# A change to a kernel

A Trainium2 kernel in raw Bass. Each change is traced through the code before it is run; then its result is given, and at the end why.

## The inputs

From the reference program:

~~~python
D_MODEL = 1024
BATCH = 1
SEQ = 256
DEPTH = 1
MIX_WIDTH = D_MODEL
HEAD_DIM = 64
ATTN_WIDTH = MIX_WIDTH // 2
N_Q_HEADS = ATTN_WIDTH // HEAD_DIM
N_KV_HEADS = 2
KV_GROUP = N_Q_HEADS // N_KV_HEADS
KV_WIDTH = N_KV_HEADS * HEAD_DIM
WINDOW = 128
ATTN_BLOCK = 128
LRU_WIDTH = MIX_WIDTH - ATTN_WIDTH
LRU_BLOCKS = 8
LRU_BLOCK_W = LRU_WIDTH // LRU_BLOCKS
CONV_WIDTH = 4
LRU_C = 8.0
IN_SPLITS = [ATTN_WIDTH, ATTN_WIDTH + KV_WIDTH, ATTN_WIDTH + 2 * KV_WIDTH, ATTN_WIDTH + 2 * KV_WIDTH + LRU_WIDTH]
IN_COLS = ATTN_WIDTH + 2 * KV_WIDTH + 2 * LRU_WIDTH
N_EXPERTS = 32
TOP_K = 4
D_EXPERT = D_MODEL
SWIGLU_LIMIT = 7.0
SWIGLU_ALPHA = 1.702
MOE_BLOCK = 256
EPS = 1e-6
DEPTH_2 = 2
GRID_W = 64
ROPE_THETA = 10000.0
Q_BLOCK = 128
MLA_HEADS = 8
MLA_Q_LORA = 256
MLA_KV_LORA = 128
MLA_NOPE = 64
MLA_ROPE = 32
MLA_V = 64
MLA_QK = MLA_NOPE + MLA_ROPE
GQA_HEADS = 8
GQA_KV_HEADS = 2
GQA_HEAD_DIM = 64
POOL_WINDOWS = (2, 4, 8, 16)
POOL_GROUPS = 4
POOL_GROUP = 128
CONV_W = 3
def setup_inputs(seed=0):
    out = dict(first_inputs(seed))
    for name, value in second_inputs(seed + 1).items():
        if name != "x":
            out[name + "_2"] = value
    return out
def setup_inputs(seed=0):
    import zlib
    import numpy as np
    out = dict(_drawn_inputs(seed))
    spreads = {}
    factors = {'b_rg_a': 8.0,
     'b_rg_x': 8.0,
     'sinks': 8.0,
     'b_router': 3.63,
     'b_gu': 6.686,
     'b_down': 8.0,
     'mla_q_norm_g_2': 6.686,
     'mla_q_head_g_2': 7.095,
     'mla_k_head_g_2': 6.75,
     'gqa_q_head_g_2': 8.0,
     'gqa_k_head_g_2': 8.0,
     'ffn_conv_b_2': 5.591}
    for name, (base, spread) in spreads.items():
        noise = np.random.default_rng([zlib.crc32(name.encode()), seed]).standard_normal(out[name].shape)
        drawn = base * np.exp(spread * noise) if base else spread * noise
        out[name] = __import__('jax').numpy.asarray(drawn.astype(out[name].dtype))
    for name, factor in factors.items():
        out[name] = (out[name] * factor).astype(out[name].dtype)
    return out
~~~

## The kernel

This version passes the check below. Parts that the changes do not touch are left out, as marked.

~~~python
from contextlib import ExitStack
import numpy as np
import concourse.bass as bass
from concourse import mybir
F32 = mybir.dt.float32
F32R = mybir.dt.float32r
I32 = mybir.dt.int32
U32 = mybir.dt.uint32
ALU = mybir.AluOpType
ACT = mybir.ActivationFunctionType
AX = mybir.AxisListType
P = 128
# ... lines 13 to 18 left out
NH = 8
# ... lines 20 to 22 left out
MQ = 96
# ... lines 24 to 62 left out
class Fills:
    def __init__(self, order, nbanks, first=0):
        self.order = [(x[0], x[1], x[2] if len(x) > 2 else first + n % nbanks) for n, x in enumerate(order)]
        self.index = {name: n for n, (name, _, _) in enumerate(self.order)}
        self.count = {"act": 0, "dve": 0}
        self.drain, self.prior, last = [], [], {}
        for n, (_, who, bank) in enumerate(self.order):
# ... lines 70 to 73 left out
    def bank(self, name):
        return self.order[self.index[name]][2]
    def full(self, name):
        return self.index[name] + 1
# ... lines 78 to 155 left out
VEC2 = {"attn_norm": 8, "q_norm": 2, "kv_norm": 1, "q_head": 1, "k_head": 1, "gq_head": 1, "gk_head": 1,
# ... lines 157 to 163 left out
def build(nc, dram, out, stop=None):
# ... lines 165 to 173 left out
    with ctx:
# ... lines 175 to 196 left out
        def v2(name, i=None):
            o, w = V2[name]
            return vec2[:, o:o + w] if i is None else vec2[:, o + i:o + i + 1]
# ... lines 200 to 228 left out
        layer = [("w_lat", 8 * 416), ("w_gq0", 8 * 256), ("w_gq1", 8 * 256), ("w_po0", 8 * 256),
                 ("w_gkv", 8 * 384), ("w_po1", 8 * 256), ("ga0", 8 * 256), ("ga1", 8 * 256), ("w_uq", 2 * 768), ("w_ukv", 1024), ("ga2", 8 * 256),
                 ("pool_w", 4 * P)] + [(f"ga{n}", 8 * 256) for n in range(3, NG - NI)] \
# ... lines 232 to 235 left out
        LAY_LAST = {"w_lat": "ckv", "w_gq0": "gq0", "w_gkv": "gk",
                    "w_uq": "uq3", "w_ukv": "uv1", "pool_w": "pl1", "up0": "up1"}
# ... lines 238 to 349 left out
        sg_full, sg_ready = signal("sg_full", R), signal("sg_ready", R)
        y_full, y_ready = signal("y_full", R), signal("y_ready", R)
        combined = signal("combined", R)
        pick_ready, pickg_ready = signal("pick_ready", 1), signal("pickg_ready", 1)
        bias_split, bias_ready, sel_ready = signal("bias_split"), signal("bias_ready"), signal("sel_ready", 1)
        e_chain = signal("expert_dve_chain", 3 * R)
        fin_chain = signal("final_dve_chain")
        x2_ready = signal("x2_ready")
        fin_full = signal("fin_full")
        xin_ready = signal("xin_ready")
        take = Carve(spare=True)
        L = {}
        tail = Carve()
        tail.areas[0][1] = HEAP - 3 * DT * T - 96
        assert tail.areas[0][1] >= SPLIT - (RING - LRING)
        take.areas[0][2] = tail.areas[0][1]
        L["sq"], L["rs"], L["mk"] = tail(NH, T), tail(NH, T), tail(NH, T)
        L["stat"], L["rq"] = tail(3, 8), tail(4, 2 * NH)
        xgain = L["mk"]
        xg2_end = SPLIT - (RING - LRING)
        xgain2 = heap[:, xg2_end - DT * T:xg2_end].rearrange("p (a b) -> p a b", a=DT)
        gu_at = V1["b_gu"][0]
        c2 = vec1[:, gu_at:gu_at + T]
        gain0 = vec1[:, gu_at + T + DT * (NL + 1):gu_at + T + DT * (NL + 2)]
        gains = vec1[:, gu_at + T:gu_at + T + DT * (NL + 1)].rearrange("p (l k) -> p l k", k=DT)
        L["cq"], L["ckv"], L["krope"] = take(2, T), take(T), take(T)
        L["gq"], L["gk"], L["gv"] = take(4, T), take(2, T), take(TT, P)
        L["pool"] = take(4, T + 2 * PAD)
        L["sumA"], L["sumB"] = take(T + 2 * PAD), take(T + 2 * PAD)
        L["mq"], L["mv"] = take(NH, T), take(TT, 512)
        L["gates"] = take(24, T)
        turned_at = [take(4, T) for _ in range(3)][0:2]
        turned_g = L["gates"][:, 20:24, :], L["gates"][:, 14:16, :]
        turned_k = L["rs"]
        rgk = L["rq"][:, 3, :].rearrange("p (a b) -> p a b", a=TT)[:, :, 0:4]
        o_hi = [h_hi[:, 0:4, :], h_hi[:, 4:8, :], f_hi[:, 4:8, :]]
        o_lo = [h_lo[:, 0:4, :], h_lo[:, 4:8, :], f_hi[:, 8:12, :]]
        merged_hi, merged_lo = f_hi[:, 12:20, :], f_lo[:, 0:8, :]
        L["p"] = L["rs"].rearrange("p a b -> p (a b)")[:, 0:3 * 512].rearrange("p (a b) -> p a b", a=3)
        L["pT"] = L["sq"].rearrange("p a b -> p (a b)").rearrange("p (a b) -> p a b", a=4)
        L["h"] = L["mq"]
        summed = L["sq"], L["mk"]
        h_full = L["mk"]
        ff_t = L["rs"][:, 4:8, :]
        conv_t = L["mk"]
        silu_t = L["sq"]
        up_t = [L["sq"][:, 4:6, :], L["sq"][:, 6:8, :]]
        heads = [f"m{h}" for h in range(NH)] + [f"g{h}" for h in range(NH)]
        order = [("ss1", "dve"), ("cq", "dve"), ("ckv", "dve"), ("gq0", "dve"), ("gq1", "dve"), ("po0", "act"),
# ... lines 399 to 407 stand in the diff
        for i in range(2 * NH + 3):
            if i < 2 * NH:
                order.append((f"s_{att[i]}", "act"))
            if 2 <= i < 2 * NH + 2:
                order.append((f"t_{att[i - 2]}", "act"))
            if i < 4:
                order.append((f"ga{i + 8}", "act"))
            if i >= 4 and i % 2 == 0:
                order.append((f"o_{att[i - 4]}", "dve"))
        order += [(f"br{2 * h + r}{b}", "dve") for h in range(2) for b in BR for r in range(2)]
        order += [(f"wo{i}", "dve") for i in range(4)] + [("ss2", "dve")]
        order += [(f"up{f}", "dve") for f in range(FT)] + [(f"dn{i}", "dve", b) for i, b in enumerate(DOWN_BANKS)]
        LF = Fills(order, 8)
        assert len({LF.bank(x) for x in ("dn0", "dn1", "dn2", "dn3", "up20", "up21")}) == 6
        assert LF.bank("ss1") != LF.bank("dn3") and LF.bank("cq") not in [LF.bank(f"dn{i}") for i in (1, 2, 3)]
        lay_full = signal("lay_full", len(order))
        lay_drained = {"act": signal("lay_drained_act", LF.count["act"]),
                       "dve": signal("lay_drained_dve", LF.count["dve"])}
        l_dchain = signal("layer_dve_chain", LCH["dve"])
        l_pchain = signal("layer_pool_chain", LCH["pool"])
        S = {name: signal(f"l_{name}", per) for name, per in {
            "vecs": 1, "sq1": 4, "var1": 1, "std1": 2, "xg": 2 * DT, "h1": 7, "lsq": 1, "lvar": 1, "lstd": 1, "lat": 1,
            "gsq": 1, "gvar": 1, "gstd": 1, "rope_g": 1, "qvar": 1, "qstd": 1,
            "ksq": 1, "kvar": 1, "kstd": 1, "rope_m": 3, "krope": 1, "mixed": 1,
            "swapped_g": 8 * 16, "swapped_q": 4 * 16, "swapped_k": 2 * 16,
            "nmax": 2 * NH, "fold": 2, "pnorm": 2 * NH, "merged": 4, "sq2": 4, "var2": 1, "std2": 1,
            "h2": 2, "vals": FT, "conv": FT, "silu": FT, "ffact": FT,
            "hfull": 2, "hhi": 16, "whi": NW + FT + 10, "wlo": NW + FT + 10, "wused": 8, "fhi": FT, "flo": FT}.items()}
        def unit(n):
            if n < FT:
                src = piece(lay_stream, f"up{n // 2}", 8, 2)[:, :, :, P * (n % 2):P * (n % 2 + 1)]
                name, src = f"up{n // 2}", src.rearrange("p k g n -> p (k g) n")
            else:
                i, c = divmod(n - FT, 3)
                name = f"down{i}{c}"
                src = piece(lay_stream, name, min(DN_K, FT - DN_K * c))
            shape = src.shape
            hi, lo = (x[:, n % 2, 0:shape[1] * shape[2]].rearrange("p (a b) -> p a b", a=shape[1]) for x in (w_hi, w_lo))
            before = n - 2
            if before < 2:
                free = (lay_full, LF.full("wo3"))
            elif before < FT:
                free = (lay_full, LF.full(f"up{before}"))
            else:
                i, c = divmod(before - FT, 3)
                free = (lay_full, LF.full(f"dn{i}")) if c == 2 else (S["wused"], 2 * i + c + 1)
            return name, src, hi, lo, free
        def early_unit(n):
            name, rows = (FIRST[n], DT) if n < NI else (f"ga{n - NI}", DT) if n < NG else (f"br{BR[(n - NG) % 3]}{(n - NG) // 3}", 4) if n < NG + NB else \
# ... lines 457 to 459 left out
        def used(name):
# ... lines 461 to 464 left out
            if name.startswith("ga"):
# ... lines 466 to 473 left out
        def partners(eng, pairs, half, first, last, done):
            for dst, src in pairs:
                for lo in range(first, last, 2 * half):
                    for a, b in ((lo, lo + half), (lo + half, lo)):
                        eng.dma_start(dst[a:a + half], src[b:b + half]).then_inc(done.sem, 16)
# ... lines 479 to 492 left out
        def _(sp):
# ... lines 494 to 573 left out
            def load_layer(l, names, before):
# ... lines 575 to 578 left out
                for name in names:
# ... lines 580 to 622 left out
                    elif name.startswith("ga"):
# ... lines 624 to 657 left out
        def _(pe):
# ... lines 659 to 1074 left out
            for l in range(NL):
                def lay(name):
                    return opened(LF, lay_drained, name, l)
                def arrived(name):
                    pe.wait_ge(*lay_in.here(name, l))
                def tiles(name, w, cols, x, nk=DT, parts=P):
                    b = halves(lay(name), parts)
# ... lines 1082 to 1085 left out
                def squares(name, ones, x, groups, parts=P):
                    b = halves(lay(name), parts)
# ... lines 1088 to 1090 left out
                def done(sig, n=1):
                    pe.wait_ge(S[sig].sem, S[sig].at(n, l))
# ... lines 1093 to 1102 left out
                def split_tile(out, w, cols, x, nk, first=False):
                    hi, lo = w
                    for k in range(nk):
                        if first and k % 4 == 0:
                            done("h1", 2 + k // 4)
# ... lines 1108 to 1112 left out
                def by_unit(name, n):
                    done("wlo", n + 1)
                    b = halves(lay(name))
# ... lines 1116 to 1118 left out
                def gates(n):
                    by_unit(f"ga{n}", NI + n)
# ... lines 1121 to 1123 left out
                ss1 = lay("ss1")
                b = halves(lay("cq"))
                for k in range(DT):
                    done("xg", k + 1)
# ... lines 1128 to 1130 left out
                    if k == DT - 3:
                        if l == 0:
                            final_squares()
                        done("sq1", 4)
                        done("fold", 1)
# ... lines 1136 to 1138 left out
                b = halves(lay("ckv"))
# ... lines 1140 to 1145 left out
                by_unit("po0", 1)
                arrived("w_gkv")
                w = piece(lay_stream, "w_gkv", 8)
                done("h1")
                b = halves(lay("gv"))
                for a in range(2):
                    last = product(b[:, a, 0:P], lambda k: L["h"][:, k, P * a:P * (a + 1)],
                                   lambda k: w[:, k, 256:384], DT)
                last.then_inc(lay_full.sem, 1)
                by_unit("gk", 2)
                by_unit("po1", 3)
                done("lsq")
                squares("sslat", const("ones"), L["sq"], [(0, 2), (2, 1)])
                done("gsq")
                def by_query(name, slots, rows, sums, n):
                    b = lay(name)
                    for t in range(TT):
                        for i in range(slots):
                            o = NH * t + n * i
                            last = mm(b[:, o:o + n], rows(i)[:, P * t:P * (t + 1)], sums, start=True, stop=True)
                    last.then_inc(lay_full.sem, 1)
                by_query("ssgq", 4, lambda i: L["sq"][:, 3 + i, :], const("pair").rearrange("p (a b) -> p a b", a=2)[:, :, 0], 2)
                by_query("ssgk", 2, lambda i: L["gates"][:, i, :], const("pair").rearrange("p (a b) -> p a b", a=2)[:, :, 0], 2)
                gates(0)
                def to_rows(bank, column, parts):
                    for a in range(2):
                        for t in range(TT):
                            last = nc.tensor.transpose(bank[0:parts, T * a + P * t:T * a + P * (t + 1)],
                                                       column(a, t).to_broadcast([P, parts]), ident)
                    last.then_inc(lay_full.sem, 1)
                done("gstd")
                to_rows(lay("rgk"), lambda a, t: L["rq"][:, 3, NH * t + 2 * a:NH * t + 2 * a + 1], P)
                gates(1)
                done("lat")
                arrived("w_uq")
                w = piece(lay_stream, "w_uq", 2)
                for i in range(4):
                    tiles(f"uq{i}", w, 2 * MQ * i, lambda k: L["cq"][:, k, :], 2, MQ)
                arrived("w_ukv")
                w = piece(lay_stream, "w_ukv", 8)
                for i in range(4):
                    b = halves(lay(f"uk{i}"))
                    for a in range(2):
                        last = mm(b[0:HD, a, :], w[:, 2 * i + a, 0:HD], L["ckv"], start=True, stop=True)
                    last.then_inc(lay_full.sem, 1)
                for t in range(TT):
                    b = lay(f"uv{t}")
                    mm(b[:, :].rearrange("p (a b) -> p a b", a=NH), L["ckv"][:, P * t:P * (t + 1)], w[:, :, HD:P],
# ... lines 1194 to 1205 stand in the diff
                for i in range(2):
                    b = halves(lay(f"pl{i}"))
                    for a in range(2):
# ... lines 1209 to 1215 stand in the diff
                    if i < 2 * NH:
                        if i == 0:
                            done("rope_g")
                        if i == NH:
                            done("rope_m", 3)
                        name = att[i]
                        n = int(name[1])
                        b = halves(lay(f"s_{name}"))
                        if name[0] == "m":
                            q, k = L["mq"][0:MQ, n, :], L["mk"][0:MQ, n, :]
                        else:
                            r = slice(HD * (n % 2), HD * (n % 2) + HD)
                            q, k = L["gq"][r, n // 2, :], L["gk"][r, n // 4, :]
                        for a in range(2):
                            last = mm(b[:, a, :], q[:, P * a:P * (a + 1)], k, start=True, stop=True)
                        last.then_inc(lay_full.sem, 1)
                    if 2 <= i < 2 * NH + 2:
                        done("pnorm", i - 1)
                        b = lay(f"t_{att[i - 2]}")
                        pr = L["p"][:, (i - 2) % 3, :].rearrange("p (a b) -> p a b", a=2)
                        for st in range(2):
                            for a in range(2):
                                last = nc.tensor.transpose(b[:, T * st + P * a:T * st + P * (a + 1)],
                                                           pr[:, a, P * st:P * (st + 1)], ident)
                        last.then_inc(lay_full.sem, 1)
                    if i < 4:
                        gates(i + 8)
                    if i == 2 * NH:
                        pe.wait_ge(lay_drained["dve"].sem, lay_drained["dve"].at(LF.drain[LF.index["pl1"]][1], l))
                        done("wlo", NG + 1)
                        pooled = [None, None]
                    if 2 * NH <= i < 2 * NH + 2:
                        r = i - 2 * NH
                        pooled[r] = halves(lay(f"br{r}{BR[0]}"))
                        for a in range(2):
                            split_steps(pooled[r][:, a, :], early_unit(NG)[2:], 2 * P * r + P * a, (o_hi[2], o_lo[2]),
                                        range(3 if a else 4), 4)
                    if i >= 4 and i % 2 == 0:
                        b = lay(f"o_{att[i - 4]}")
                        for g in (i - 4, i - 3):
                            drained_act(f"t_{att[g]}")
                            n = int(att[g][1])
                            r = slice(HD * (n % 2), HD * (n % 2) + HD)
                            for st in range(2):
                                v = L["mv"][:, st, HD * n:HD * (n + 1)] if att[g][0] == "m" else \
                                    L["gv"][:, st, HD * (n // 4):HD * (n // 4 + 1)]
                                last = mm(b[r, 0:T], v, L["pT"][:, g % 4, T * st:T * (st + 1)],
                                          start=st == 0, stop=st == 1)
# ... lines 1264 to 1267 left out
                for n in range(1, NB):
                    done("wlo", NG + n + 1)
# ... lines 1270 to 1273 left out
                    for r in range(2):
                        b = halves(lay(f"br{2 * (n // 3) + r}{br}"))
# ... lines 1276 to 1278 left out
                for i in range(4):
                    done("wlo", NG + NB + i + 1)
                    b = halves(lay(f"wo{i}"))
                    _, _, hi, lo = early_unit(NG + NB + i)
                    for k in range(DT):
                        if i == 0 and k % 2 == 0:
                            done("h1", 3 + k // 2 + 1)
# ... lines 1286 to 1292 left out
                def plain(b, f, ks):
                    w = piece(lay_stream, "up0", 8, 2)
                    for k in ks:
                        if f == 0:
                            done("xg", DT + k + 1)
# ... lines 1298 to 1301 left out
                ss2 = lay("ss2")
                b = halves(lay("up0"))
                plain(b, 0, range(4))
                done("fold", 2)
                mm(ss2[:, 0:T], const("ones"), L["sq"][:, 0, :], start=True, stop=False)
                done("sq2", 4)
# ... lines 1308 to 1311 left out
                plain(halves(lay("up1")), 1, range(DT)).then_inc(lay_full.sem, 1)
                for f in range(2, FT):
                    done("wlo", NW + f - 1)
                    _, _, hi, lo, _ = unit(f)
                    b = halves(lay(f"up{f}"))
                    for g in range(2):
                        for k in range(DT):
                            if f == 2 and g == 0 and k % 4 == 0:
                                done("h2", k // 4 + 1)
# ... lines 1321 to 1325 left out
                for i in range(4):
                    b = halves(lay(f"dn{i}"))
                    for c in range(3):
                        if i == 0:
                            done("flo", min(DN_K * (c + 1), FT))
                        done("wlo", NW + FT + 3 * i + c - 1)
# ... lines 1332 to 1342 left out
        def _(act):
            f = nc.scalar.activation
            def full(name):
                act.wait_ge(mix_full.sem, MIXFILLS.full(name))
                return psum[MIXFILLS.bank(name)]
# ... lines 1348 to 1508 left out
            for l in range(NL):
                def full(name):
                    act.wait_ge(lay_full.sem, lay_full.at(LF.full(name), l))
                    return psum[LF.bank(name)]
# ... lines 1513 to 1520 left out
                def two(b):
                    return b.rearrange("p (a b) -> p a b", a=2)
# ... lines 1523 to 1526 left out
                def gates(n):
                    o = 8 * (n % 3) + 2 * (n // 3)
                    out_of(f"ga{n}", L["gates"][:, o:o + 2, :], func=ACT.Tanh, scale=0.5)
                    lead(NI + n + 2)
                def out_dve(name):
                    act.wait_ge(lay_drained["dve"].sem, lay_drained["dve"].at(LF.drain[LF.index[name]][1], l))
                ready("vecs")
                lead(0)
                f(L["rs"][:, 1, :], c2, ACT.Sqrt).then_inc(S["std1"].sem, 1)
                ready("var1")
                f(L["rs"][:, 0, :], L["rs"][:, 0, :], ACT.Sqrt).then_inc(S["std1"].sem, 1)
                lead(1)
                out_dve("ckv")
                f(L["sq"][:, 0:2, :], L["cq"], ACT.Square)
                f(L["sq"][:, 2, :], L["ckv"], ACT.Square).then_inc(S["lsq"].sem, 1)
                ready("h1")
                for i in range(2):
                    f(h_hi[:, 4 * i:4 * i + 4, :], L["h"][:, 4 * i:4 * i + 4, :], ACT.Copy).then_inc(S["hhi"].sem, 1)
                full("gq1")
                lead(2)
                out_of("po0", L["pool"][:, 0:2, PAD:PAD + T])
                lead(3)
                out_of("gv", L["gv"], lambda b: two(b)[:, :, 0:P])
                full("gk")
                lead(4)
                out_dve("gk")
                f(L["sq"][:, 3:7, :], L["gq"], ACT.Square)
                f(L["gates"][:, 0:2, :], L["gk"], ACT.Square).then_inc(S["gsq"].sem, 1)
                out_of("po1", L["pool"][:, 2:4, PAD:PAD + T])
                lead(5)
                ready("lvar")
                f(L["rs"][:, 0:2, :], L["rs"][:, 0:2, :], ACT.Sqrt).then_inc(S["lstd"].sem, 1)
                ready("gvar")
                f(L["rq"][:, 1, :], L["rq"][:, 1, :], ACT.Sqrt, scale=1.0 / HD)
                f(rgk, rgk, ACT.Sqrt).then_inc(S["gstd"].sem, 1)
                gates(0)
                gates(1)
                for i in range(4):
                    b = two(full(f"uq{i}"))[0:MQ]
                    f(L["mq"][0:MQ, 2 * i:2 * i + 2, :], b, ACT.Identity, scale=v2("q_head", 0)[0:MQ])
                    f(L["sq"][0:MQ, 2 * i:2 * i + 2, :], b, ACT.Square).then_inc(lay_drained["act"].sem, 1)
                own("uq3")
                partners(act, [(turned_at[n], L["mq"][:, 4 * n:4 * n + 4, :]) for n in range(2)], 16, 64, MQ, S["swapped_q"])
                for i in range(4):
                    out_of(f"uk{i}", L["mk"][0:HD, 2 * i:2 * i + 2, :], lambda b: two(b)[0:HD])
                f(L["mk"][64:96, :, :], L["krope"][64:96, :].unsqueeze(1).to_broadcast([32, NH, T]), ACT.Copy) \
                    .then_inc(S["krope"].sem, 1)
                for t in range(TT):
                    out_of(f"uv{t}", L["mv"][:, t, :], lambda b: b)
                full("ssq")
                ready("krope")
                own("uk3")
# ... lines 1579 to 1589 stand in the diff
                gates(6)
                out_dve("rk3")
                partners(act, [(turned_k, L["mk"])], 16, 64, MQ, S["swapped_k"])
                gates(7)
                for i in range(2 * NH + 3):
                    if i < 2 * NH:
                        b = two(full(f"s_{att[i]}"))
                        ready("nmax", i + 1)
                        scale = two(L["rq"][:, 0 if att[i][0] == "m" else 1, :])[:, :, int(att[i][1])]
                        st = L["stat"][:, i % 3, :]
                        pr = two(L["p"][:, i % 3, :])
                        f(pr[:, 0, :], b[:, 0, :], ACT.Exp, scale=scale[:, 0:1], bias=st[:, 2:3], accum_out=st[:, 4:5])
                        f(pr[:, 1, :], b[:, 1, :], ACT.Exp, scale=scale[:, 1:2], bias=st[:, 3:4], accum_out=st[:, 5:6]) \
                            .then_inc(lay_drained["act"].sem, 1)
                    if 2 <= i < 2 * NH + 2:
                        out_of(f"t_{att[i - 2]}", L["pT"][:, (i - 2) % 4, :], lambda b: b)
                    if i < 4:
                        gates(i + 8)
                    if i >= 4 and i % 2 == 0:
                        n = int(att[i - 4][1])
                        f(o_hi[0 if att[i - 4][0] == "m" else 1][:, n // 2, :], full(f"o_{att[i - 4]}")[:, 0:T], ACT.Copy) \
                            .then_inc(S["hhi"].sem, 1)
                def merged_lead(h):
                    for i in (2 * h, 2 * h + 1):
                        ready("merged", i + 1)
                        f(merged_hi[:, 2 * i:2 * i + 2, :], summed[h][:, 4 * (i % 2):4 * (i % 2) + 2, :], ACT.Copy) \
                            .then_inc(S["hhi"].sem, 1)
                for n in range(NB):
                    full(f"br{2 * (n // 3) + 1}{BR[n % 3]}")
                    if n == NB - 1:
                        merged_lead(1)
                    lead(NG + n + 2)
                    if n == 2:
                        merged_lead(0)
                for i in range(4):
                    if i < 2:
                        full(f"wo{i}")
                        lead(NG + NB + i + 2)
                    act.wait_ge(lay_drained["dve"].sem, lay_drained["dve"].at(LF.drain[LF.index[f"wo{i}"]][1], l))
                    f(L["sq"][:, 2 * i:2 * i + 2, :], xT[:, 2 * i:2 * i + 2, :], ACT.Square).then_inc(S["sq2"].sem, 1)
                def leading(n):
                    name, src, hi, _, free = unit(n)
                    act.wait_ge(*lay_in.here(name, l))
                    act.wait_ge(free[0].sem, free[0].at(free[1], l))
                    f(hi, src, ACT.Copy).then_inc(S["whi"].sem, 1)
                leading(2)
                ready("var2")
                f(L["rs"][:, 0, :], L["rs"][:, 0, :], ACT.Sqrt).then_inc(S["std2"].sem, 1)
# ... lines 1638 to 1642 left out
                for ft in range(FT + 2):
                    if ft < FT:
# ... lines 1645 to 1647 left out
                        else:
                            leading(ft + 2)
                            b = two(full(f"up{ft}"))
                        if ft >= 4:
                            ready("ffact", ft - 3)
                        for g in range(2):
                            c = g * FT + ft
                            ins = f(conv_t[:, 2 * (ft % 4) + g, :], b[:, g, :], ACT.Identity,
                                    scale=v2("conv_w", 2 * FT + c), bias=v2("conv_b", c))
# ... lines 1657 to 1673 left out
        def _(dve):
# ... lines 1675 to 1677 left out
            def full(name):
                dve.wait_ge(mix_full.sem, MIXFILLS.full(name))
                return psum[MIXFILLS.bank(name)]
            def taken(ins):
                ins.then_inc(mix_drained["dve"].sem, 1)
            def own(name):
                dve.wait_ge(mix_drained["dve"].sem, MIXFILLS.drain[MIXFILLS.index[name]][1])
            def variance(name, dst, n, ready):
                taken(v.tensor_scalar(dst, full(name)[:, 0:T], 1.0 / n, EPS, ALU.mult, ALU.add))
# ... lines 1687 to 1710 left out
            def modulation(r):
                b = full(f"at{r}").rearrange("p (b g n) -> p g b n", b=4, g=4)[:, :, :, 0]
                taken(v.tensor_tensor(modT[:, 16 * r:16 * r + 16].rearrange("p (g b) -> p g b", g=4), b,
# ... lines 1714 to 1726 left out
            for i in range(2):
                dve.wait_ge(conv_base.sem, i + 1)
                for j in range(3):
                    for t in (2 * i, 2 * i + 1):
                        ins = v.scalar_tensor_tensor(out=xc[:, t, :], in0=xr[:, t, j:j + T], scalar=v1("conv_w", 4 * t + j),
# ... lines 1732 to 1761 left out
            def masked(half):
                hs = slice(4 * half, 4 * half + 4)
                for h in range(4 * half, 4 * half + 4):
                    b = full(f"s{h}")
                    taken(v.scalar_tensor_tensor(out=probs[:, h, :], in0=b[:, 0:384], scalar=HD ** -0.5, in1=const("band"),
# ... lines 1767 to 1786 left out
            for t in range(4):
                ins = v.scalar_tensor_tensor(out=merged[:, 4 + t, :], in0=lru_a[:, t, :], scalar=v1("g_lru", t),
# ... lines 1789 to 1796 left out
            for t in range(4):
                ins = v.scalar_tensor_tensor(out=merged[:, t, :], in0=attnT[:, t, :], scalar=v1("g_attn", t),
# ... lines 1799 to 1805 left out
            def added(i):
                b = full(f"mo{i}")
                for a in range(2):
                    k = 2 * i + a
                    ins = v.scalar_tensor_tensor(out=xT[:, k, :], in0=b[:, T * a:T * (a + 1)],
                                                 scalar=modT[:, 16 + k:17 + k], in1=xT[:, k, :],
                                                 op0=ALU.mult, op1=ALU.add)
                    if a:
                        taken(ins)
# ... lines 1815 to 1835 left out
            taken(v.tensor_tensor(lg, b[:, 0:2 * NE].rearrange("p (a b) -> p a b", a=2),
# ... lines 1837 to 1852 left out
            taken(v.tensor_copy(counts_i[0:1, 0:NE], b[0:1, 64:96]))
# ... lines 1854 to 1968 left out
            for l in range(NL):
                c = Chain(dve, l_dchain, l)
                def full(name):
                    dve.wait_ge(lay_full.sem, lay_full.at(LF.full(name), l))
                    return psum[LF.bank(name)]
                def taken(ins):
                    ins.then_inc(lay_drained["dve"].sem, 1)
# ... lines 1976 to 1981 left out
                def two(b):
                    return b.rearrange("p (a b) -> p a b", a=2)
                def mean(dst, src, n):
                    return v.tensor_scalar(dst, src, 1.0 / n, EPS, ALU.mult, ALU.add)
                def scaled(dst, g, r, **kw):
                    return v.scalar_tensor_tensor(out=dst, in0=dst, scalar=g, in1=r, op0=ALU.mult, op1=ALU.mult)
                v.tensor_copy(vec2[:, :], vec2_all[:, bass.ds(l, 1), :].rearrange("p a b -> p (a b)")) \
                    .then_inc(S["vecs"].sem, 1)
                def rest_early(n):
                    _, src, hi, lo = early_unit(n)
                    ready("whi", n + 1)
                    v.tensor_tensor(lo, src, hi.bitcast(F32), ALU.subtract).then_inc(S["wlo"].sem, 1)
                ready("vecs")
                r1 = L["rs"][:, 0, :]
                taken(v.scalar_tensor_tensor(out=r1, in0=full("ss1")[:, 0:T], scalar=1.0 / D, in1=c2, op0=ALU.mult,
# ... lines 1997 to 2002 left out
                c.mark(v.memset(c2, 1.0))
                def by_token(dst, src):
                    n = dst.shape[1]
                    r = L["rs"][0:dst.shape[0], 0, :].unsqueeze(1).to_broadcast([dst.shape[0], n, T])
                    return v.tensor_tensor(dst, src, r, ALU.mult)
                if l == 0:
                    dve.wait_ge(xin_ready.sem, DT)
                taken(by_token(L["cq"], two(full("cq"))))
                b = two(full("ckv"))
                c.mark(by_token(L["ckv"].unsqueeze(1), b[:, 0:1, :]))
                taken(v.tensor_tensor(L["krope"][64:96, :], b[64:96, 1, :], L["rs"][64:96, 0, :], ALU.mult))
                v.tensor_tensor(L["h"], xgain, r1.unsqueeze(1).to_broadcast([P, DT, T]), ALU.mult).then_inc(S["h1"].sem, 1)
                rest_early(0)
                ready("h1")
                for i in range(2):
                    ready("hhi", i + 1)
                    v.tensor_tensor(h_lo[:, 4 * i:4 * i + 4, :], L["h"][:, 4 * i:4 * i + 4, :],
                                    h_hi[:, 4 * i:4 * i + 4, :].bitcast(F32), ALU.subtract).then_inc(S["h1"].sem, 1)
                rest_early(1)
                c.mark(v.tensor_tensor(xT[:, :, :], xT[:, :, :], L["rs"][:, 1, :].unsqueeze(1).to_broadcast([P, DT, T]),
                                       ALU.mult))
                taken(by_token(L["gq"][:, 0:2, :], two(full("gq0"))))
                taken(v.tensor_copy(L["gq"][:, 2:4, :], two(full("gq1"))))
                rest_early(2)
                rest_early(3)
                taken(v.tensor_copy(L["gk"], two(full("gk"))))
                own("gk")
                c.settle()
                rest_early(4)
                b = two(full("sslat"))
                c.mark(mean(L["rs"][:, 0, :], b[:, 0, :], 256))
                taken(mean(L["rs"][:, 1, :], b[:, 1, :], 128))
                own("sslat")
                v.reciprocal(L["rs"][:, 0:2, :], L["rs"][:, 0:2, :]).then_inc(S["lvar"].sem, 1)
                rest_early(5)
                ready("lstd")
                for k in range(2):
                    c.mark(scaled(L["cq"][:, k, :], v2("q_norm", k), L["rs"][:, 0, :]))
                scaled(L["ckv"], v2("kv_norm", 0), L["rs"][:, 1, :]).then_inc(S["lat"].sem, 1)
                rq = L["rq"]
                taken(mean(rq[:, 1, :], full("ssgq")[:, 0:2 * NH], HD))
                taken(mean(rgk, full("ssgk")[:, 0:2 * NH].rearrange("p (a b) -> p a b", a=TT)[:, :, 0:4], HD))
                own("ssgk")
                c.mark(v.reciprocal(rq[:, 1, :], rq[:, 1, :]))
                v.reciprocal(rgk, rgk).then_inc(S["gvar"].sem, 1)
                ready("gsq")
                c.mark(v.tensor_scalar(L["gq"], L["gq"], v2("gq_head", 0), None, ALU.mult))
                taken(scaled(L["gk"], v2("gk_head", 0), two(full("rgk"))))
                rest_early(6)
# ... lines 2052 to 2067 stand in the diff
                    n = x.shape[1]
                    c.mark(v.tensor_tensor(x, x, table.unsqueeze(1).to_broadcast([x.shape[0], n, T]), ALU.mult))
                for i in range(2):
                    b = full(f"pl{i}")
                    for k in (2 * i, 2 * i + 1):
                        c.mark(v.tensor_scalar(o_hi[2][:, k, :], b[:, T * (k % 2):T * (k % 2 + 1)], v2("pool_scale", k), None,
                                               ALU.mult))
                c.settle()
                for i in range(2):
                    b = full(f"pl{i}")
                    for k in (2 * i, 2 * i + 1):
                        ins = v.scalar_tensor_tensor(out=o_lo[2][:, k, :], in0=b[:, T * (k % 2):T * (k % 2 + 1)],
                                                     scalar=v2("pool_scale", k), in1=o_hi[2][:, k, :].bitcast(F32),
                                                     op0=ALU.mult, op1=ALU.subtract)
                        if k % 2:
# ... lines 2083 to 2088 stand in the diff
                rest_early(11)
                c.settle()
                own("pl1")
                c.mark(v.tensor_tensor(L["gq"], L["gq"], turned_g[0], ALU.add))
                v.tensor_tensor(L["gk"], L["gk"], turned_g[1], ALU.add).then_inc(S["rope_g"].sem, 1)
                rest_early(12)
                ready("swapped_k", 2 * 16)
                by_angle(const("sin_m")[rot], turned_k[rot])
                by_angle(const("cos_m")[rot], mk)
                c.settle()
                v.tensor_tensor(mk, mk, turned_k[rot], ALU.add).then_inc(S["rope_m"].sem, 1)
                ready("rope_m", 1)
                ready("qstd")
                for i in range(2 * NH + 4):
                    if i < 2 * NH:
                        b = full(f"s_{att[i]}")
                        scale = two(rq[:, 0 if att[i][0] == "m" else 1, :])[:, :, int(att[i][1])]
                        st = L["stat"][:, i % 3, :]
                        c.step(v.tensor_reduce(st[:, 0:2], two(b), AX.X, ALU.max))
                        v.scalar_tensor_tensor(out=st[:, 2:4], in0=st[:, 0:2], scalar=-1.0, in1=scale, op0=ALU.mult,
                                               op1=ALU.mult).then_inc(S["nmax"].sem, 1)
                    if 1 <= i <= 2 * NH:
                        out_act(f"s_{att[i - 1]}")
                        st = L["stat"][:, (i - 1) % 3, :]
                        c.step(v.reciprocal(st[:, 6:8], st[:, 4:6]))
                        pr = two(L["p"][:, (i - 1) % 3, :])
                        v.tensor_tensor(pr, pr, st[:, 6:8].unsqueeze(2).to_broadcast([P, 2, T]), ALU.mult) \
                            .then_inc(S["pnorm"].sem, 1)
                    if i < 4 or i == 2 * NH + 1:
                        rest_early(13 + min(i, 4))
                    if i >= 5 and i % 2:
                        name = att[i - 5]
                        br, k = 0 if name[0] == "m" else 1, int(name[1]) // 2
                        b = full(f"o_{name}")
                        ready("hhi", 2 + (i - 3) // 2)
                        taken(v.tensor_tensor(o_lo[br][:, k, :], b[:, 0:T], o_hi[br][:, k, :].bitcast(F32), ALU.subtract))
                    if i == 0:
                        ready("swapped_q", 4 * 16)
                        by_angle(const("cos_m")[rot], mq)
                        for n in range(2):
                            by_angle(const("sin_m")[rot], turned_at[n][rot])
                    elif i == 1:
                        for n in range(2):
                            part = mq[:, 4 * n:4 * n + 4, :]
                            v.tensor_tensor(part, part, turned_at[n][rot], ALU.add).then_inc(S["rope_m"].sem, 1)
                    elif i == 2:
                        ready("rope_m", 3)
                out_act("ga11")
                for h in range(2):
                    for j, br in enumerate(BR):
                        for i in (2 * h, 2 * h + 1):
                            o = 4 * (i % 2)
                            acc, tmp = summed[h][:, o:o + 2, :], summed[h][:, o + 2:o + 4, :]
                            g = L["gates"][:, 8 * br + 2 * i:8 * br + 2 * i + 2, :]
                            taken(v.scalar_tensor_tensor(out=tmp if j else acc, in0=g, scalar=1.0, in1=two(full(f"br{i}{br}")),
# ... lines 2144 to 2155 left out
                        rest_early(NG + 3 * h + j + 2)
                c.settle()
                for i in range(4):
                    taken(v.scalar_tensor_tensor(out=xT[:, 2 * i:2 * i + 2, :], in0=two(full(f"wo{i}")), scalar=0.5,
                                                 in1=xT[:, 2 * i:2 * i + 2, :], op0=ALU.mult, op1=ALU.add))
                    own(f"wo{i}")
                    for k in (2 * i, 2 * i + 1):
                        v.tensor_scalar(xgain2[:, k, :], xT[:, k, :], v2("ffn_norm", k), None, ALU.mult).then_inc(S["xg"].sem, 1)
                    if i < 2:
                        rest_early(NG + NB + i + 2)
# ... lines 2166 to 2170 left out
                taken(mean(r1, full("ss2")[:, 0:T], D))
# ... lines 2172 to 2183 left out
                for ft in range(FT + 2):
                    if ft < FT:
                        if ft < 2:
                            taken(by_token(up_t[ft], two(full(f"up{ft}"))))
                            b = up_t[ft]
                            own(f"up{ft}")
                        else:
                            rest(ft + 2)
                            b = two(full(f"up{ft}"))
                        ready("vals", ft + 1)
                        for tap in (0, 2):
                            for g in range(2):
                                dst = conv_t[:, 2 * (ft % 4) + g, :]
                                to, src = (slice(1, T), slice(0, T - 1)) if tap == 0 else (slice(0, T - 1), slice(1, T))
                                ins = v.scalar_tensor_tensor(out=dst[:, to], in0=b[:, g, src],
                                                             scalar=v2("conv_w", 2 * FT * tap + g * FT + ft),
                                                             in1=dst[:, to], op0=ALU.mult, op1=ALU.add)
                                if ft >= 2 and tap == 2 and g == 1:
                                    taken(ins)
# ... lines 2203 to 2222 left out
                def added(i):
                    taken(v.tensor_tensor(xT[:, 2 * i:2 * i + 2, :], two(full(f"dn{i}")), xT[:, 2 * i:2 * i + 2, :],
# ... lines 2225 to 2237 left out
        def _(pool):
# ... lines 2239 to 2242 left out
            for l in range(NL):
# ... lines 2244 to 2265 left out
                for i, w in enumerate(POOLS):
# ... lines 2267 to 2278 left out
                    ins = g.tensor_tensor(x[:, PAD:PAD + T], dst[:, 0:T], x[:, PAD:PAD + T], ALU.subtract)
# ... lines 2280 to 2288 left out
def kernel(**inputs):
# ... lines 2290 to 2306 left out
    for l in range(NL):
        y = {k: v[l] for k, v in x.items() if k.endswith("_2")}
        two = {
            "attn_norm": tiled(y["attn_norm_g_2"]), "q_norm": tiled(y["mla_q_norm_g_2"]),
            "kv_norm": tiled(y["mla_kv_norm_g_2"]), "q_head": rows(y["mla_q_head_g_2"], 1),
            "k_head": rows(y["mla_k_head_g_2"], 1), "gq_head": rows(y["gqa_q_head_g_2"], 2),
# ... lines 2313 to 2316 left out
        layers.append(np.concatenate([two[k] for k in VEC2], 1))
# ... lines 2318 to 2337 left out
~~~

## The check

Each version is built for the chip and then run in the instruction-level simulator with its race detector on. The run must end, and the outputs must be finite and agree with the reference within bounds. A version can fail by a data race, a semaphore race, a deadlock, NaN or inf, wrong values, a read of memory that it has not written, or a refusal by the build. The simulator fills memory that was never written with NaN and refuses most reads of bytes that still belong to an earlier tile.

## Change 1, to the kernel above

~~~diff
--- before.py
+++ after.py
@@ -399,9 +399,9 @@
                  ("gv", "act"), ("gk", "dve"), ("po1", "act"), ("sslat", "dve"), ("ssgq", "dve"),
                  ("ssgk", "dve"), ("ga0", "act"), ("rgk", "dve"), ("ga1", "act")]
         order += [(f"uq{i}", "act") for i in range(4)] + [(f"uk{i}", "act") for i in range(4)]
-        order += [("uv0", "act"), ("uv1", "act"), ("ssq", "dve"), ("ssk", "dve"), ("ga2", "act")]
-        order += [(f"rk{i}", "dve") for i in range(4)]
-        order += [("pl0", "dve"), ("pl1", "dve")] + [(f"ga{n}", "act") for n in range(3, 7)]
+        order += [("uv0", "act"), ("uv1", "act"), ("ssq", "dve"), ("ga2", "act"), ("ssk", "dve")]
+        order += [("pl0", "dve"), ("pl1", "dve"), ("ga3", "act")] + [(f"rk{i}", "dve") for i in range(4)]
+        order += [(f"ga{n}", "act") for n in range(4, 7)]
         order += [("ga7", "act")]
         att = heads[NH:] + heads[:NH]
         DOWN_BANKS = (2, 3, 4, 5)
@@ -1194,12 +1194,9 @@
                        start=True, stop=True).then_inc(lay_full.sem, 1)
                 drained_act("uq3")
                 by_query("ssq", NH, lambda i: L["sq"][0:MQ, i, :], const("ones", 1)[0:MQ, :], 1)
+                gates(2)
                 done("ksq")
                 by_query("ssk", NH, lambda i: L["sq"][0:MQ, i, :], const("ones", 1)[0:MQ, :], 1)
-                gates(2)
-                done("kstd")
-                for i in range(4):
-                    to_rows(lay(f"rk{i}"), lambda a, t: L["rq"][:, 2, NH * t + 2 * i + a:NH * t + 2 * i + a + 1], MQ)
                 arrived("pool_w")
                 done("mixed")
                 w = piece(lay_stream, "pool_w", 4)
@@ -1209,7 +1206,11 @@
                         last = mm(b[:, a, :], w[:, 2 * i + a, :], L["pool"][:, 2 * i + a, PAD:PAD + T],
                                   start=True, stop=True)
                     last.then_inc(lay_full.sem, 1)
-                for n in range(3, 7):
+                gates(3)
+                done("kstd")
+                for i in range(4):
+                    to_rows(lay(f"rk{i}"), lambda a, t: L["rq"][:, 2, NH * t + 2 * i + a:NH * t + 2 * i + a + 1], MQ)
+                for n in range(4, 7):
                     gates(n)
                 gates(7)
                 for i in range(2 * NH + 3):
@@ -1579,11 +1580,11 @@
                 f(L["sq"][0:MQ], L["mk"][0:MQ], ACT.Square).then_inc(S["ksq"].sem, 1)
                 out_dve("rgk")
                 partners(act, ((turned_g[0], L["gq"]), (turned_g[1], L["gk"])), HD // 2, 0, P, S["swapped_g"])
+                gates(2)
                 ready("qvar")
                 f(L["rq"][:, 0, :], L["rq"][:, 0, :], ACT.Sqrt, scale=1.0 / MQ).then_inc(S["qstd"].sem, 1)
                 ready("kvar")
                 f(L["rq"][:, 2, :], L["rq"][:, 2, :], ACT.Sqrt).then_inc(S["kstd"].sem, 1)
-                gates(2)
                 gates(3)
                 gates(4)
                 gates(5)
@@ -2052,16 +2053,11 @@
                 taken(mean(rq[:, 0, :], full("ssq")[:, 0:2 * NH], MQ))
                 own("ssq")
                 v.reciprocal(rq[:, 0, :], rq[:, 0, :]).then_inc(S["qvar"].sem, 1)
+                rest_early(7)
                 taken(mean(rq[:, 2, :], full("ssk")[:, 0:2 * NH], MQ))
                 own("ssk")
                 v.reciprocal(rq[:, 2, :], rq[:, 2, :]).then_inc(S["kvar"].sem, 1)
-                rest_early(7)
                 rest_early(8)
-                for i in range(4):
-                    k = L["mk"][0:MQ, 2 * i:2 * i + 2, :]
-                    taken(scaled(k, v2("k_head", 0)[0:MQ], two(full(f"rk{i}"))[0:MQ]))
-                rest_early(9)
-                rest_early(10)
                 rot = slice(HD, MQ)
                 mq, mk = L["mq"][rot], L["mk"][rot]
                 def by_angle(table, x):
@@ -2083,6 +2079,11 @@
                             taken(ins)
                         else:
                             c.mark(ins)
+                for i in range(4):
+                    k = L["mk"][0:MQ, 2 * i:2 * i + 2, :]
+                    taken(scaled(k, v2("k_head", 0)[0:MQ], two(full(f"rk{i}"))[0:MQ]))
+                rest_early(9)
+                rest_early(10)
                 ready("swapped_g", 8 * 16)
                 for table, x in (("sin_g", turned_g[0]), ("sin_g", turned_g[1]), ("cos_g", L["gq"]), ("cos_g", L["gk"])):
                     by_angle(const(table), x)
~~~

### Trace

1. Hunks in order.
 - `order`: `ga2` moves before `ssk`; `pl0`, `pl1`, `ga3` go before `rk0..3`; names keep count, PSUM banks shift.
 - PE: `gates(2)` precedes `done("ksq")`; the `kstd` wait and `rk` transposes move behind `pl` and `gates(3)`; the loop becomes `range(4, 7)`.
 - ACT: `gates(2)` moves ahead of `ready("qvar")`.
 - DVE: `rest_early(7)` moves ahead of `ssk`; the `rk` scaling of `L["mk"]` with `rest_early(9)`, `rest_early(10)` leaves its place.
 - DVE: those lines reappear after the `pl` evacuation, before `ready("swapped_g", ...)`.

2. Bank numbers, from `first + n % nbanks` with 8 banks. Counting from `ss1`=0: `rgk` 13, `ga1` 14, `uq0..3` 15-18, `uk0..3` 19-22, `uv0` 23, `uv1` 24, `ssq` 25, `ga2` 26, `ssk` 27, `pl0` 28, `pl1` 29, `ga3` 30, `rk0..3` 31-34, `ga4..ga6` 35-37, `ga7` 38. Before, `ga7` was also 38, so every later bank and both assertions on `dn`/`up` banks keep their values.

3. Does each queue follow the new order? `lay_full` is one counter, so PE must issue in list order: `ssq`, `gates(2)`, `ssk`, `pl0`, `pl1`, `gates(3)`, `rk0..3`, `gates(4..6)`, `gates(7)`. It does. DVE drains in list order are `ssq`, `ssk`, `pl0`, `pl1`, `rk0..3`; its `taken` calls come in that sequence, `pl` giving one at each odd `k`. ACT drains `uv1`, `ga2`, `ga3`, `ga4` on. No count names the wrong fill.

4. Bank reuse. The prior holders are: `ga2` after `uq3`, `ssk` after `uk0`, `pl0` after `uk1`, `pl1` after `uk2`, `ga3` after `uk3`, `rk0` after `uv0`, `rk1` after `uv1`, `rk2` after `ssq`, `rk3` after `ga2`, `ga4` after `ssk`, `ga5` after `pl0`, `ga6` after `pl1`, `ga7` after `ga3`. `lay(name)` calls `opened(LF, lay_drained, ...)`; its body is left out, but it works from the list. The DVE reads bank 4 twice for `pl0`, and the increment sits on the second pass, so `ga5` cannot enter early.

5. Weight splitting. `NI` is 4 by `by_unit("po1", 3)` and `gates(0)`. ACT `gates(n)` runs `lead(6+n)`; PE `gates(n)` needs `wlo` 5+n, that is `rest_early(4+n)`.
 - `ga2`: needs `rest_early(6)`, before the first changed DVE line.
 - `ga3`: needs `rest_early(7)`, fed by `lead(7)` in `gates(1)`.
 - `ga4`: needs `rest_early(8)`, fed by `lead(8)` in `gates(2)`.
 - `ga5`: needs `rest_early(9)`, fed by `lead(9)` in `gates(3)`.
 - `ga7`: needs `rest_early(11)`, fed by `lead(11)` in `gates(5)`.

6. Is there a cycle? DVE stops at `rest_early(8)` until ACT's `gates(2)`, which needs the `ga2` fill; PE gives that after `ssq` without DVE beyond `rest_early(6)`. ACT then meets `qvar` and `kvar`; `kvar` needs `ssk`, which needs `ksq`, issued by ACT earlier. PE runs `pl0`, `pl1`, then `ga3` with `wlo` 8, given before DVE's `ssk`. `kstd` follows on ACT, then `rk`; DVE reaches them after `pl`. `rest_early(10)` waits for `lead(10)` in `gates(4)`, whose `ga4` needs only `rest_early(8)`. Later `gates(6)` supplies `lead(12)`. The chain moves forward.

7. Could `lead(8)` hang on the stream, since ACT now waits for `ga4` before `kstd`? Stream order is `ga2`, `pool_w`, `ga3`, `ga4`. If space hung on `pool_w`, its release is the `pl1` fill, which PE reaches without `kstd`. The slot arithmetic of `load_layer`, and the Pool code behind `mixed`, are left out; no printed line makes either depend on `rk`.

8. `own("pl1")` once followed `rk3` in the drain count; now it does not cover the `L["mk"]` writes. Does `by_angle(const("cos_m")[rot], mk)` read them unordered? The Trainium skill's Vector page warns that DVE program order does not make a read-after-write safe. ACT does `out_dve("rk3")` before `partners(act, [(turned_k, L["mk"])], ...)`, and DVE does `ready("swapped_k", 2 * 16)` first. All `rk` drains therefore precede the DMA and its 32 increments, which precede that access. PE reads of `mk` follow `rope_m` 3, later still.

9. Other `mk` and `gates` accesses. The scaling writes `mk` after ACT's Square, through `ksq`, `ssk`, `kvar`, `kstd`, `rk`. `gates(2)` writes rows 16:18 while the `turned_g` DMAs use 20:24 and 14:16; rows are disjoint. The `gk` read in `by_angle` is covered by `out_dve("rgk")` ahead of `swapped_g`.

10. Chain counts: the moved `taken` lines are no `c.mark`, so `LCH` totals stand. `o_lo[2]` is still awaited by PE through the `pl1` drain, by name. The even-`k` chain marks meet the later `c.settle()`.

11. Weighing: every order, bank and split counter agrees, and no wait closes on itself. The riskiest access is the `mk` rotation no longer covered by `own("pl1")`; `out_dve("rk3")` with `ready("swapped_k", 2 * 16)` closes it. The unseen stream slots leave a small doubt about a deadlock. The forecast is a pass.

Verdict before the run: it passes the check (chance of passing: 88 in 100).

### Result

The version passed the check. It also gave the right result on a Trainium2 chip.

## Why change 1 passed

A near version failed with a data race:

~~~text
PsumBankConflict: PSUM bank conflict (core 0): DVE READ(bank4) and the earlier PE WRITE(bank4) both use PSUM bank 4, partitions 0-31, and nothing orders them: the earlier instruction is PE instruction #3743 and engine DVE is only synchronized with PE instructions through #3701.
Prior Instruction I-2919 :  PE Matmult out=[dt.float32@bank4_set+256:[[512, 128], [1, 256]]] in=[dt.float32r@h_hi_set+1280:[[2048, 128], [1, 256]], dt.float32r@w_lo_set+3456:[[4096, 128], [1, 128]]] start_tensor_calc=False stop_tensor_calc=False tile_size=(128, 128) tile_position=(0, 0) 
[cut]
~~~

From that version to this one:

~~~diff
--- before.py
+++ after.py
@@ -2059,9 +2059,4 @@
                 v.reciprocal(rq[:, 2, :], rq[:, 2, :]).then_inc(S["kvar"].sem, 1)
                 rest_early(8)
-                for i in range(4):
-                    k = L["mk"][0:MQ, 2 * i:2 * i + 2, :]
-                    taken(scaled(k, v2("k_head", 0)[0:MQ], two(full(f"rk{i}"))[0:MQ]))
-                rest_early(9)
-                rest_early(10)
                 rot = slice(HD, MQ)
                 mq, mk = L["mq"][rot], L["mk"][rot]
@@ -2085,4 +2080,9 @@
                         else:
                             c.mark(ins)
+                for i in range(4):
+                    k = L["mk"][0:MQ, 2 * i:2 * i + 2, :]
+                    taken(scaled(k, v2("k_head", 0)[0:MQ], two(full(f"rk{i}"))[0:MQ]))
+                rest_early(9)
+                rest_early(10)
                 ready("swapped_g", 8 * 16)
                 for table, x in (("sin_g", turned_g[0]), ("sin_g", turned_g[1]), ("cos_g", L["gq"]), ("cos_g", L["gk"])):
~~~

The deciding rule is in the code. `lay_drained["dve"]` is one counter, and `LF.drain` numbers its increments in the order of `order`. The DVE must therefore drain its fills in that order.

The list now puts `pl0` and `pl1` before `rk0` to `rk3`. The DVE keeps to it because `taken(scaled(k, ...))` stands after the `pl` loops. Fill indices are `pl0` 28 and `ga5` 36, so both use bank 4. PE may open `ga5` only at the count that belongs to `pl0`, and that increment comes with the last of `pl0`'s reads, in the second `pl` loop.

The near version left the `rk` block before the `pl` loops. The `taken` of `rk0` then supplied the count that the list gives to `pl0`, so `ga5` could open while the DVE still had to read `pl0`. The message gives a DVE read of bank 4 against an earlier PE write from `h_hi` and `w_lo`, operands that fit a gate fill. That the pair is `pl0` and `ga5` is likely; the message does not name the fills.

The PSUM page says that different engines on one bank and quadrant collide without arbitration, so that order would be unsafe on a chip too (not run there). This version gave the right result on a chip.

The trace in hindsight. The forecast was right. Step 3 decided it, by matching the DVE's `taken` sequence to the list; step 4 adds that `ga5` reuses `pl0`'s bank. The bank numbers, split counts and the 32 DMA increments recount correctly.

One phrase in step 6 is false: "whose `ga4` needs only `rest_early(8)`". That fill also needs the drain of `ssk` (27 and 35 share bank 3), and PE reaches it only after `kstd` and the `rk` transposes. All of these come before `rest_early(10)`, so no cycle follows.

Steps 3, 4 and 7 rest partly on left-out lines: the loop body in `Fills` that fills `drain`, the body of `opened`, and the slot arithmetic and Pool code. The run settles the doubt about a stream deadlock for this version.

To carry over. When fills are reordered in a list that numbers a shared drain counter, check that the draining engine's increments move into the same order, and see which later fill reuses each moved fill's bank.
